# A change to a kernel

A Trainium2 kernel in raw Bass. Each change is traced through the code before it is run; then its result is given, and at the end why.

## The inputs

From the reference program:

~~~python
D_MODEL = 1024
BATCH = 1
SEQ = 512
DEPTH = 2
N_META = 16
POOL_WIDTH = D_MODEL // 2
POOL_WINDOWS = (2, 4, 8, 16)
POOL_GROUPS = len(POOL_WINDOWS)
POOL_GROUP_DIM = POOL_WIDTH // POOL_GROUPS
N_HEADS = 8
QK_NOPE_DIM = 64
QK_ROPE_DIM = 32
QK_HEAD_DIM = QK_NOPE_DIM + QK_ROPE_DIM
V_HEAD_DIM = 64
MLA_WIDTH = N_HEADS * V_HEAD_DIM
KV_LORA_RANK = 256
Q_LORA_RANK = 768
ROPE_THETA = 10000.0
NORM_EPS = 1e-6
Q_BLOCK = 128
MASK_VALUE = -1e30
IN_SPLITS = (POOL_WIDTH, POOL_WIDTH, Q_LORA_RANK, KV_LORA_RANK, QK_ROPE_DIM, MLA_WIDTH, D_MODEL, D_MODEL)
D_IN = sum(IN_SPLITS)
IN_SPLIT_POINTS = tuple(int(v) for v in np.cumsum(IN_SPLITS)[:-1])
DEPTH_2 = 1
N_ATTN_HEADS = 8
SUB_HEAD_DIM = 64
V_HEAD_DIM_2 = 2 * SUB_HEAD_DIM
ATTN_WIDTH = N_ATTN_HEADS * V_HEAD_DIM_2
LAMBDA_BASE = 0.8
LAMBDA_AMP = 0.6
LAMBDA_RATE = 0.3
LRU_WIDTH = 1024
LRU_BLOCKS = 8
LRU_BLOCK_DIM = LRU_WIDTH // LRU_BLOCKS
CONV_WIDTH = 4
CONV_PAD_LEFT = (CONV_WIDTH - 1) // 2
LRU_C = 8.0
def setup_inputs(seed=0):
    out = dict(first_inputs(seed))
    for name, value in second_inputs(seed + 1).items():
        if name != "x":
            out[name + "_2"] = value
    return out
def setup_inputs(seed=0):
    import zlib
    import numpy as np
    out = dict(_drawn_inputs(seed))
    spreads = {}
    factors = {'norm_gain': 3.384,
     'pool_scale': 7.432,
     'q_a_norm_gain': 8.0,
     'kv_a_norm_gain': 8.0,
     'q_norm_gain': 8.0,
     'k_norm_gain': 8.0,
     'b_gates_2': 47.126,
     'q_norm_gain_2': 24.272,
     'k_norm_gain_2': 12.934,
     'attn_subln_gain_2': 109.695,
     'lru_ba_2': 200.0,
     'lru_bi_2': 200.0,
     'norm2_gain_2': 9.779,
     'b_group_router_2': 34.634,
     'b_expert_router_2': 44.8,
     'norm1_gain_2': 3.254,
     'lambda_q1_2': 6.163,
     'lambda_k1_2': 5.797,
     'lambda_k2_2': 5.626,
     'conv_w_2': 27.728,
     'conv_b_2': 64.0,
     'lru_wa_2': 45.512,
     'lru_wi_2': 43.408,
     'lru_lambda_2': 41.824,
     'w_lru_o_2': 8.0}
    for name, (base, spread) in spreads.items():
        noise = np.random.default_rng([zlib.crc32(name.encode()), seed]).standard_normal(out[name].shape)
        drawn = base * np.exp(spread * noise) if base else spread * noise
        out[name] = __import__('jax').numpy.asarray(drawn.astype(out[name].dtype))
    for name, factor in factors.items():
        out[name] = (out[name] * factor).astype(out[name].dtype)
    return out
~~~

## The kernel

This version passes the check below. Parts that the changes do not touch are left out, as marked.

~~~python
import math
from contextlib import ExitStack
import numpy as np
import concourse.bass as bass
from concourse import mybir
from concourse.alu_op_type import AluOpType as ALU
F32 = mybir.dt.float32
I32 = mybir.dt.int32
F32R = mybir.dt.float32r
U32 = mybir.dt.uint32
ACT = mybir.ActivationFunctionType
AX = mybir.AxisListType
P = 128
D = 1024
DC = D // P
SEQ = 512
META = 16
T = META + SEQ
# ... lines 19 to 22 left out
NOPE, ROPE, VD = 64, 32, 64
QK = NOPE + ROPE
QR, KVR = 768, 256
QC, KC = QR // P, KVR // P
POOLW = 512
PG = POOLW // P
# ... lines 29 to 32 left out
PAD = 16
LV = 22
C_U, C_Z, C_Q, C_ROPE, C_ZM, C_GP, C_GM = 0, 512, 1024, 2048, 2080, 2592, 3616
R_L, R_A, R_B, R_R, R_S, R_X, R_M, R_W, R_P, R_Q, R_WT, R_END = (
    0, 80, 400, 720, 800, 824, 904, 968, 1032, 1112, 1176, 1184)
R_V = 1200
R_KEY, R_TOP, R_SLOT = R_A, R_A + 128, R_A + 132
R_SEL, R_TO = (R_B, R_B + 64), (R_B + 128, R_B + 192)
SLOTS = 3
SLOT_F = 4096
# ... lines 43 to 46 left out
K_TIE = K_BD + P
K_LT = K_TIE + 16
K_IOTA = K_LT + P
K_TOKEN = K_IOTA + P
K_FIRST = K_TOKEN + 4
K_ONES = K_FIRST + 16
OVER = 7
# ... lines 54 to 57 left out
S = SEQ
QT = S // P
# ... lines 60 to 65 left out
GROUPS, EPG = 4, 4
EXPERTS = GROUPS * EPG
# ... lines 68 to 111 left out
        self.layer, self.before = None, {}
    def mark(self, sem, label=None, by=1):
        if self.layer == 0:
            self.before.setdefault(sem.name, self.value.get(sem.name, 0))
        self.value[sem.name] = self.value.get(sem.name, 0) + by
        if label is not None:
            assert (sem.name, label, self.layer) not in self.marks, label
            self.marks[sem.name, label, self.layer] = (self.inside and self.inside[0], self.value[sem.name])
# ... lines 120 to 138 left out
    def at(self, sem, label, back=0):
        if self.known is None:
            return 1
        marks = self.known.marks
        if self.layer is not None and back and self.layer == 0:
            return self.known.before[sem.name]
        if self.layer is not None and (sem.name, label, self.layer) in marks:
            return marks[sem.name, label, self.layer - back][1]
        key = (sem.name, label, None)
        loop, v = marks[key if key in marks else (sem.name, label, LAYERS - 1)]
        return self._value(sem.name, loop, v, back)
    def slot(self, label):
        if self.known is None:
            return 0
        slots = self.known.slots
        return next(slots[label, x] for x in (self.layer, None, LAYERS - 1) if (label, x) in slots)
# ... lines 155 to 158 left out
def program(nc, a, out, known=None, debug=None):
    n = Counts(known)
    mark, at, now = n.mark, n.at, n.now
    with ExitStack() as ctx:
# ... lines 163 to 174 left out
        upad, upad_split = sb_split("upad", [P, PG, PAD + T])
        zp, zp_split = sb_split("zp", [P, PG, T])
        latent, latent_split = sb_split("latent", [P, QC + KC, T])
# ... lines 178 to 182 left out
        o, o_split = sb_split("o", [P, PG, T])
        trig, trig_split = sb_split("trig", [P, 2, T])
        const = sb("const", [P, K_TIE])
        ones = sb("ones", [P, P])
        vecs = sb("vecs", [P, LAYERS * LV])
        lv = sb("lv", [P, LV])
        small = sb("small", [P, 16])
# ... lines 190 to 197 left out
        logits = sb("logits", [P, QT, GROUPS + EXPERTS])
        rt = sb("rt", [P, 1, 8])
        rows_of = sb("rows_of", [P, EXPERTS + 1], U32)
# ... lines 201 to 204 left out
        def late(k, count):
            return rope_w[:, k - K_TIE:k - K_TIE + count]
# ... lines 207 to 210 left out
        flat = latent[:, :, :].rearrange("p c t -> p (c t)")
# ... lines 212 to 250 left out
        ident, mask = const[:, K_IDENT:K_IDENT + P], const[:, K_MASK:K_MASK + P]
        xr = hres[:, :, META:T]
        h2 = h[:, :, 0:S]
        inv2 = inv[:, META:T]
        mean_tok, eps_tok, scale_tok = (logits[:, 0, i * QT:(i + 1) * QT] for i in range(3))
        h2_low = [ring_split[:, LOW + c * T:LOW + c * T + S] for c in range(DC)]
        h2_up = [h_split[:, c, 0:S] for c in range(DC)]
        y_up = [latent_split[:, c, 0:S] for c in range(DC)]
        y_low = [zp_split[:, c, 0:S] if c < PG else o_split[:, c - PG, 0:S] for c in range(DC)]
# ... lines 260 to 266 stand in the diff
        v2 = workf[:, 0:QT * D].rearrange("p (j n) -> p j n", j=QT)
        merged = work[:, :, 0:S]
        lru_x = latent
        gelu = [zp[:, c, 0:S] if c < PG else o[:, c - PG, 0:S] for c in range(DC)]
# ... lines 271 to 280 left out
        PAIRS = 16
        x_tok = workf[:, 0:QT * D].rearrange("p (i d) -> p i d", i=QT)
# ... lines 283 to 290 stand in the diff
        kropef_split = krope_split[:, :, :].rearrange("p c t -> p (c t)")
        x_gath = [flat[:, i * D:(i + 1) * D] for i in range(2)]
        x_up = [flat_split[:, 2 * D:3 * D], vflat[:, 0:D]]
# ... lines 294 to 299 left out
        RAW, UPS, HALF_W = 5, 6, SLOT_F // 2
        raw = [ring[:, i * SLOT_F:(i + 1) * SLOT_F] for i in (2, 0, 1)] + [hres[:, :, :].rearrange("p c t -> p (c t)")[:, 0:SLOT_F],
                                                                              qkf[:, 0:SLOT_F]]
# ... lines 303 to 312 stand in the diff
        act_evacuated = sem("act_evacuated")
        dve_evacuated = sem("dve_evacuated")
        act_made = sem("act_made")
        dve_made = sem("dve_made")
        pool_made = sem("pool_made")
        dve_step = sem("dve_step")
# ... lines 319 to 334 left out
        y_zeroed = sem("y_zeroed")
        summed = sem("summed")
        raw_loaded = [sem(f"raw_loaded{i}") for i in range(RAW)]
        w_up_made = sem("w_up_made")
        w_low_made = sem("w_low_made")
        first_half = sem("first_half")
# ... lines 341 to 381 left out
        def rope_weight(of):
            return of[:, :].rearrange("p (k m) -> p k m", k=DC)
# ... lines 384 to 390 stand in the diff
        place2 = dict(zip(GRANULES2, PLACE2))
        def spent_by(name):
# ... lines 393 to 452 left out
        def weight_up(jobs_, i):
            _, name, _ = jobs_[i]
            places = places_up(jobs_)
# ... lines 456 to 482 left out
        granules = [("gate", 0), ("up", 0)]
# ... lines 484 to 487 left out
        def granule_done(i):
            kind, e = granules[i]
            return {"gate": "g", "up": "eu", "down": "y"}[kind], e
        def granule_half(i, half, of):
            k, m = (DC, HID) if granules[i][0] != "down" else (HID // P, D)
            x = up_half[(2 * i + half) % UPS] if of == "up" else \
                (raw_low if of == "low" else raw)[i % RAW][:, half * HALF_W:(half + 1) * HALF_W]
            return x.rearrange("p (k m) -> p k m", m=m)
# ... lines 496 to 501 left out
        def _(sp):
# ... lines 503 to 544 left out
            for i, name in enumerate(("lambda_q1_2", "lambda_k1_2", "lambda_q2_2", "lambda_k2_2")):
                sp.dma_start(lamt[:, i * SUB:(i + 1) * SUB], a[name].to_broadcast([P, SUB])).then_inc(rest_loaded, 16)
# ... lines 547 to 562 left out
            for n.layer in range(LAYERS):
                for i, (name, src) in enumerate(layer_granules(n.layer)):
                    if n.layer or i >= 4:
                        load_granule(i, name, src)
                    if n.layer == LAYERS - 1 and name == "gm2":
# ... lines 568 to 570 left out
                        for x, gains in enumerate(("q_norm_gain_2", "k_norm_gain_2")):
                            sp.dma_start(gain2[:, x, :], a[gains].to_broadcast([P, SUB])).then_inc(const_loaded, 16)
# ... lines 573 to 575 left out
            sp.dma_start(rope_w[:, 0:K_END - K_TIE], a["const"][:, K_TIE:K_END]).then_inc(late_loaded, 16)
# ... lines 577 to 609 left out
            for i, (kind, e) in enumerate(granules):
                slot = i % RAW
                if i == SLOTS:
                    for t in range(QT):
                        sp.wait_ge(act_evacuated, at(act_evacuated, ("h_tok", t)))
                        sp.dma_start(h_rows[t * P:(t + 1) * P, :], h_tok[:, t, :]).then_inc(h_stored, 16)
                if i >= RAW:
# ... lines 617 to 623 stand in the diff
                else:
                    sp.wait_ge(h_stored, 16 * QT)
                    sp.wait_ge(x_in[0], 16)
                sp.dma_start(raw[slot].rearrange("p (k m) -> p k m", k=DC if kind != "down" else HID // P),
                             a[f"w_expert_{kind}_2"][0, e].rearrange("(k p) n -> p k n", p=P))\
                    .then_inc(raw_loaded[slot], 16)
            sp.wait_ge(psum_filled, at(psum_filled, ("y", EXPERTS - 1)))
# ... lines 631 to 637 left out
            for i in range(QT):
                sp.wait_ge(combined, i + 1)
                sp.dma_start(out[0, i * P:(i + 1) * P, :], x_tok[:, i, :]).then_inc(stored, 16)
            sp.wait_ge(stored, 16 * QT)
            if debug is not None:
                sp.wait_ge(dve_evacuated, at(dve_evacuated, ("out2", DC - 1)))
# ... lines 644 to 646 left out
        def _(pe):
# ... lines 648 to 652 left out
            def accumulator(label, reader):
                slot = len(jobs) % ACCS
                if len(jobs) >= ACCS:
                    for x in jobs[-ACCS]:
                        released(*x)
                jobs.append([(label, reader, n.layer)])
                n.slots[label, n.layer] = slot
                return acc[:, slot, :, :]
            def done(ins, label):
                ins.then_inc(psum_filled, 1)
                mark(psum_filled, label)
            def keep_busy(dst, count, moved):
                for _ in range(count):
                    nc.tensor.matmul(dst, ones[:, :], moved, start=True, stop=True)
# ... lines 667 to 674 left out
            def product(label, reader, lhs, rhs, rows_=P, at_row=0, before=None):
                dst = accumulator(label, reader)
                for k, w in enumerate(lhs):
                    if before:
                        before(k)
                    for half in range(2):
                        ins = nc.tensor.matmul(dst[at_row:at_row + rows_, half, 0:HALF], w,
                                               rhs(k)[:, half * HALF:(half + 1) * HALF],
                                               start=(k == 0), stop=(k == len(lhs) - 1),
                                               skip_group_check=True)
                done(ins, label)
            def product_split(label, reader, up, low, before=None):
# ... lines 687 to 693 left out
                for k in range(last + 1):
                    if before:
                        before(k)
                    for half in range(2):
                        c = slice(half * HALF, (half + 1) * HALF)
                        for i, (w, x) in enumerate(((w1, up[k]), (w1, low[k]), (w0, up[k]))):
                            ins = nc.tensor.matmul(dst[0:rows_, half, 0:HALF], w[:, k, :], x[:, c],
                                                   start=(k == 0 and i == 0), stop=(k == last and i == 2),
                                                   skip_group_check=True)
                done(ins, label)
            def first_products():
                dst = [accumulator(("c", c), act_evacuated) for c in range(2)]
                for k in range(DC):
                    pe.wait_ge(dve_made, at(dve_made, ("hlow", k)))
                    for c in range(2):
# ... lines 709 to 711 left out
                        for half in range(2):
                            t = slice(half * HALF, (half + 1) * HALF)
                            for i, (w, x) in enumerate(((w1, h_up[k]), (w1, h_low[k]), (w0, h_up[k]))):
                                ins = nc.tensor.matmul(dst[c][:, half, 0:HALF], w[:, k, :], x[:, t],
                                                       start=(k == 0 and i == 0), stop=(k == DC - 1 and i == 2),
                                                       skip_group_check=True)
# ... lines 718 to 975 left out
            def lx_passes(step):
                for x in range(passes_to[step], passes_to[step + 1]):
# ... lines 978 to 986 left out
                    ins = nc.tensor.matmul(lx_at[-1], w[:, k, :], moved[k], start=x == 0, stop=x == LX_PASSES - 1,
                                           skip_group_check=True)
# ... lines 989 to 1031 left out
            def lru(u):
# ... lines 1033 to 1036 left out
                if d == 0:
                    pe.wait_ge(pool_made, at(pool_made, ("conv", c)))
# ... lines 1039 to 1062 left out
            def router_product(dst, k):
                pe.wait_ge(dve_made, at(dve_made, ("h3", k)))
                r = SPAN * (k % 4)
# ... lines 1066 to 1072 stand in the diff
                for c in range(DC):
                    ins = nc.tensor.transpose(dst[:, c * P:(c + 1) * P], xr[:, c, i * P:(i + 1) * P], ident)
                done(ins, ("x_tok", i))
            for m in range(DC):
                product3(("out2", m), dve_evacuated, m2_up, m2_low,
                         before=(lambda k: pe.wait_ge(dve_made, at(dve_made, ("m2low", k)))) if m == 0 else None)
                if m == DC - 3:
# ... lines 1080 to 1119 stand in the diff
            BANK = {"g": acc[:, 0, 0, :], "eu": acc[:, 0, 1, :], "ht": acc[:, 3, 0, :], "pick": acc[:, 3, 1, :]}
            TWO = {"xt": acc[:, 1, :, :], "y": acc[:, 2, :, :]}
            def turn_tokens(label, source):
# ... lines 1123 to 1132 left out
            def three(dst, up, low, w_up_, w_low_, start, stop):
                for i, (x, w) in enumerate(((up, w_up_), (low, w_up_), (up, w_low_))):
                    ins = nc.tensor.matmul(dst, x, w, start=start and i == 0, stop=stop and i == 2,
                                           skip_group_check=True)
                return ins
            def into_hidden(kind, e):
# ... lines 1139 to 1141 left out
                for half in range(2):
                    pe.wait_ge(w_low_made, 2 * i + half + 1)
# ... lines 1144 to 1147 left out
                    if half == 0:
                        ins.then_inc(first_half, 1)
# ... lines 1150 to 1154 left out
            def out_of_hidden(e):
                i = granule_no["down", e]
                hu, hl = (t.rearrange("p (k s) -> p k s", k=HID // P) for t in (ht_up, ht_low))
                for half in range(2):
                    pe.wait_ge(w_low_made, 2 * i + half + 1)
# ... lines 1160 to 1166 left out
                    if half == 0:
                        ins.then_inc(first_half, 1)
# ... lines 1169 to 1235 left out
                        ins = nc.tensor.matmul(BANK["pick"][:, 0:1], picks[0][:, i, :],
                                               late(K_TOKEN + i, 1), start=(i == 0), stop=(i == QT - 1))
# ... lines 1238 to 1250 left out
        def _(act):
# ... lines 1252 to 1263 left out
            nc.scalar.activation(cosT, krope[NOPE:QK, 1, :], ACT.Sin, scale=-1.0,
                                 bias=small[NOPE:QK, 0:1]).then_inc(act_made, 1)
# ... lines 1266 to 1529 left out
            def result2(label):
                act.wait_ge(psum_filled, at(psum_filled, label))
                return acc[:, n.slot((label)), 0, :]
            def evacuated(ins, label):
                ins.then_inc(act_evacuated, 1)
                mark(act_evacuated, label)
            def made(ins, label):
                ins.then_inc(act_made, 1)
                mark(act_made, label)
            def root2(label, dst, width):
                evacuated(nc.scalar.activation(dst, result2(label), ACT.Sqrt, scale=1.0 / width,
                                               bias=small[:, 1:2]), label)
# ... lines 1542 to 1595 left out
            for s in range(STEPS2):
                if s < len(items2):
# ... lines 1598 to 1602 left out
                    for c in range(2):
                        b = 2 * (s % 2) + c
                        ins = nc.scalar.activation(probs2[s % 3][c], acc[:, slot, c, :], ACT.Exp, scale=SCALE2,
                                                   bias=rt[:, 0, b:b + 1], accum_out=rt[:, 0, 4 + b:5 + b])
# ... lines 1607 to 1630 left out
            for c in range(DC + LAG):
# ... lines 1632 to 1634 left out
                if c >= LAG:
# ... lines 1636 to 1638 left out
                    elif i == 0:
                        act.wait_ge(pool_made, at(pool_made, ("conv", DC - 1)))
# ... lines 1641 to 1644 left out
            for c in range(DC):
                act.wait_ge(pool_made, at(pool_made, ("lgs", c)))
                made(nc.scalar.activation(gelu[c], gelu[c], ACT.Gelu_apprx_tanh), ("gelu", c))
            def lru_gates(u):
# ... lines 1649 to 1658 left out
                evacuated(nc.scalar.activation(tmp[1], acc[:, slot, 1, :], ACT.Tanh, scale=0.5,
                                               bias=half_bias[:, b:b + 1]), ("lru", u))
                act.wait_ge(dve_made, at(dve_made, ("lru_z", u)))
                if u >= 4:
                    act.wait_ge(dve_made, at(dve_made, ("lru_y", lru_units[u - 4][1])))
# ... lines 1664 to 1670 left out
            def lru_upper(c):
                act.wait_ge(dve_made, at(dve_made, ("lru_y", c)))
# ... lines 1673 to 1698 left out
            for x, m in gl_yl[1:]:
                if x == "gl":
                    gate2(("gl", m), DC + m, DC + m)
                    if m > 1:
                        weights2_upper(job_no2["gl", m] + 2)
# ... lines 1704 to 1727 stand in the diff
                                               ACT.Copy), label)
            def gated(tag):
                act.wait_ge(psum_filled, at(psum_filled, ("g", tag)))
                act.wait_ge(dve_evacuated, at(dve_evacuated, ("ht", tag), back=1))
                evacuated(nc.scalar.activation(hid, acc[:, 0, 0, :], ACT.Silu), ("g", tag))
            def results(over, row):
                act.wait_ge(psum_filled, at(psum_filled, ("y", over)))
                act.wait_ge(y_stored, at(y_stored, ("y", over), back=1))
                evacuated(nc.scalar.activation(y_out, acc[:, 2, :, :].rearrange("p a b -> p (a b)"), ACT.Copy),
                          ("y", over))
                act.wait_ge(act_evacuated, at(act_evacuated, ("y", over)))
# ... lines 1739 to 1761 stand in the diff
                    act.wait_ge(psum_filled, at(psum_filled, ("eu", e - 2)))
                evacuated(nc.scalar.activation(x_up[e % 2], acc[:, 1, :, :].rearrange("p a b -> p (a b)"), ACT.Copy),
# ... lines 1764 to 1774 left out
            def expert_out(e):
                act.wait_ge(psum_filled, at(psum_filled, ("y", e)))
                if e:
                    act.wait_ge(y_main, 16 * e)
                evacuated(nc.scalar.activation(y_out, acc[:, 2, :, :].rearrange("p a b -> p (a b)"), ACT.Copy),
# ... lines 1780 to 1790 stand in the diff
                j = 2 * granule_no["gate", e + 1]
                weights_up(j + 2)
                weights_up(j + 3)
# ... lines 1794 to 1808 left out
            act.wait_ge(y_main, 16 * EXPERTS)
# ... lines 1810 to 1821 left out
        def _(dve):
# ... lines 1823 to 1828 left out
            def chain(ins):
                ins.then_inc(dve_step, 1)
                mark(dve_step)
                dve.wait_ge(dve_step, now(dve_step))
            def made(ins, label):
                ins.then_inc(dve_made, 1)
                mark(dve_made, label)
            def evacuated(ins, label):
                ins.then_inc(dve_evacuated, 1)
                mark(dve_evacuated, label)
# ... lines 1839 to 1906 left out
                evacuated(nc.vector.tensor_copy(sin_tok[:, :, half_:], src[:, 1, :, half_:]), "trig")
# ... lines 1908 to 2168 left out
            def result2(label):
                dve.wait_ge(psum_filled, at(psum_filled, label))
                return acc[:, n.slot((label)), 0, :]
# ... lines 2172 to 2348 left out
            for x, m in gl_yl[1:]:
# ... lines 2350 to 2353 left out
                weighed(("yl", m), ("gl", m), m, gate[:, m % 2, 0:S])
                dve.wait_ge(dve_evacuated, at(dve_evacuated, ("yl", m)))
# ... lines 2356 to 2381 stand in the diff
            evacuated(nc.vector.tensor_reduce(logits[:, :, :], src, AX.X, ALU.add), "logits_tok")
            dve.wait_ge(dve_evacuated, at(dve_evacuated, "logits_tok"))
            chain(tt(logits[:, :, :], logits[:, :, :], spread(inv_tok, GROUPS + EXPERTS), ALU.mult))
# ... lines 2385 to 2397 left out
            chain(nc.vector.tensor_reduce(R[:, R_R:R_R + 80], R[:, R_A:R_A + 320].rearrange("p (m j) -> p m j", j=4),
                                          AX.X, ALU.add))
            chain(nc.vector.tensor_reduce(R[:, R_S:R_S + 20], four, AX.X, ALU.max))
            made(tt(r(R_X, 20, 4), four, spread(R[:, R_S:R_S + 20], 4), ALU.subtract), "shifted")
# ... lines 2402 to 2407 stand in the diff
            chain(nc.vector.reciprocal(R[:, R_S:R_S + 20], R[:, R_S:R_S + 20]))
# ... lines 2409 to 2440 stand in the diff
                    dve.wait_ge(psum_filled, at(psum_filled, ("eu", e - 2)))
                evacuated(tt(x_low[e % 2], acc[:, 1, :, :].rearrange("p a b -> p (a b)"), x_up[e % 2].bitcast(F32),
                             ALU.subtract), ("xt", e))
# ... lines 2444 to 2447 left out
            def hidden_low(e):
                dve.wait_ge(act_evacuated, at(act_evacuated, ("ht", e)))
# ... lines 2450 to 2460 stand in the diff
                j = 2 * granule_no["gate", e + 1]
                weights_low(j + 2)
                weights_low(j + 3)
# ... lines 2464 to 2475 left out
            places = r(R_Q, QT, 16)
# ... lines 2477 to 2528 left out
            with dve.If(tiles > 0):
                with dve.Fori(0, tiles) as k:
# ... lines 2531 to 2536 left out
                    dve.wait_ge(psum_filled, at(psum_filled, ("pick", "+")))
                    made(nc.vector.tensor_copy(rows_of[:, 0:1], acc[:, 3, 1, 0:1]), ("rows_of", "+"))
# ... lines 2539 to 2552 left out
        def _(pool):
            nc.gpsimd.memset(vrows2, 0.0).then_inc(pool_step, 1)
            mark(pool_step)
            nc.gpsimd.memset(vrows, 0.0).then_inc(pool_made, 1)
# ... lines 2557 to 2559 left out
            def chain(ins):
                ins.then_inc(pool_step, 1)
                mark(pool_step)
                pool.wait_ge(pool_step, now(pool_step))
# ... lines 2564 to 2579 left out
            def low_part(dst, src, up, of, label):
                pool.wait_ge(act_made, at(act_made, of))
                nc.gpsimd.tensor_tensor(dst, src, up.bitcast(F32), ALU.subtract).then_inc(pool_made, 1)
# ... lines 2583 to 2587 left out
            for n.layer in range(LAYERS):
                pool.wait_ge(square_sum, at(square_sum, "sum", back=1))
                for c in range(1, QC + KC):
# ... lines 2591 to 2602 left out
                    else:
                        ins.then_inc(pool_made, 1)
# ... lines 2605 to 2609 left out
                for g in range(PG):
# ... lines 2611 to 2629 left out
                    ins.then_inc(pool_made, 1)
                    mark(pool_made, ("window", g))
                for i in range(len(JOBS_B)):
                    weights_low_part(JOBS_B, i)
                    if i == 1 and n.layer == LAYERS - 1:
                        nc.gpsimd.memset(o[:, :, 0:META], 0.0).then_inc(pool_made, 1)
# ... lines 2636 to 2641 left out
            def weights2_lower(i):
                label, name, j = JOBS_2[i]
                pool.wait_ge(act_made, at(act_made, ("wup",) + label))
                nc.gpsimd.tensor_tensor(columns2(name, j, ring_split), columns2(name, j), weight2_up(i).bitcast(F32),
                                        ALU.subtract).then_inc(pool_made, 1)
                mark(pool_made, ("wlow",) + label)
            for c in range(DC):
# ... lines 2649 to 2652 left out
                else:
                    pool.wait_ge(pool_made, at(pool_made, ("conv", c - 1)))
# ... lines 2655 to 2664 left out
                nc.gpsimd.tensor_tensor(lru_x[:, c, 0:S], y, z, ALU.add).then_inc(pool_made, 1)
                mark(pool_made, ("conv", c))
            for c in range(DC):
                pool.wait_ge(act_evacuated, at(act_evacuated, ("lg", c)))
                nc.gpsimd.tensor_tensor(gelu[c], gelu[c], inv2, ALU.mult).then_inc(pool_made, 1)
                mark(pool_made, ("lgs", c))
            pool.wait_ge(dve_made, at(dve_made, ("lru_y", DC - 1)))
            chain(nc.gpsimd.memset(padf[:, 0:D], 0.0))
# ... lines 2673 to 2680 stand in the diff
                nc.gpsimd.indirect_dma_start(x_gath[e % 2], None, h_rows,
                                             bass.IndirectOffsetOnAxis(rows_of[:, e:e + 1], 0)).then_inc(x_in[e % 2], 16)
            pool.wait_ge(dve_made, at(dve_made, "over"))
            tiles = pool.value_load(over_i[0:1, 0:1], min_val=0, max_val=OVER)
            with pool.If(tiles > 0):
                with pool.Fori(0, tiles) as k:
                    n.enter("over", k, 1)
                    pool.wait_ge(dve_made, at(dve_made, ("rows_of", "+")))
                    pool.sem_inc(held, 1)
                    nc.gpsimd.indirect_dma_start(x_gath[0], None, h_rows,
                                                 bass.IndirectOffsetOnAxis(rows_of[:, 0:1], 0)).then_inc(x_gathered, 16)
# ... lines 2692 to 2725 left out
~~~

## The check

Each version is built for the chip and then run in the instruction-level simulator with its race detector on. The run must end, and the outputs must be finite and agree with the reference within bounds. A version can fail by a data race, a semaphore race, a deadlock, NaN or inf, wrong values, a read of memory that it has not written, or a refusal by the build. The simulator fills memory that was never written with NaN and refuses most reads of bytes that still belong to an earlier tile. The race detector takes semaphore waits and drains, with what follows from them, as order. Queue order serves between TensorE's matmuls and transposes, except in the row-tile case below; on another engine it does not order a compute instruction's write after an earlier compute instruction's read, whatever the distance. It also counts as data races, when nothing orders them, two engines on one PSUM bank and 32-partition quadrant, reads included; two matmuls from different row tiles of one tiling mode into one bank and quadrant; and two Pool instructions in which different Q7 cores both read or both write the same 16 partitions, the cores being counted from each operand's start partition. A wait on an engine's compute instruction covers its earlier compute instructions. Most reads of SBUF or PSUM bytes last written under another tensor's name are refused, padding included.

## Change 1, to the kernel above

~~~diff
--- before.py
+++ after.py
@@ -260,7 +260,7 @@
         m2_up = [qk_split[:, c, 0:S] for c in range(DC)]
         m2_low = [work_split[:, c, 0:S] for c in range(DC)]
         logits_row = v[:, 0, :]
-        squared_tok = [flat[:, i * D:(i + 1) * D] for i in range(QT)]
+        squared2 = [latent[:, c, 0:S] for c in range(DC)]
         inv_tok = rt[:, 0, 0:QT]
         q2, k2 = qk[:, 0:DC, 0:S], qk[:, DC:, 0:S]
         workf = work[:, :, :].rearrange("p c t -> p (c t)")
@@ -283,8 +283,9 @@
         h_tok = qkf[:, 0:QT * D].rearrange("p (i d) -> p i d", i=QT)
         returned = qkf[:, 0:8 * D].rearrange("p (i d) -> p i d", i=8)
         zpf = zp[:, :, :].rearrange("p c t -> p (c t)")
-        picks = [trig[:, :, :].rearrange("p c t -> p (c t)")[:, i * 512:(i + 1) * 512]
-                 .rearrange("p (i s) -> p i s", i=QT) for i in range(2)]
+        picks, picks_whole = ([x[:, :, :].rearrange("p c t -> p (c t)")[:, i * 512:(i + 1) * 512]
+                               .rearrange("p (i s) -> p i s", i=QT) for i in range(2)] for x in (trig, trig_split))
+        R_whole = o_split[:, :, :].rearrange("p c t -> p (c t)")
         vtok = v[:, :, :].rearrange("p c t -> p (c t)")
         flat_split = latent_split[:, :, :].rearrange("p c t -> p (c t)")
         kropef = krope[:, :, :].rearrange("p c t -> p (c t)")
@@ -303,10 +304,11 @@
         raw_low = [ring_split[:, i * SLOT_F:(i + 1) * SLOT_F] for i in (2, 0, 1)] \
             + [x[:, :, :].rearrange("p c t -> p (c t)")[:, 0:SLOT_F] for x in (hres_split, qk_split)]
         h_halves, qk_halves = (x[:, :, :].rearrange("p c t -> p (c t)") for x in (h_split, qk_split))
-        up_half = [h_halves[:, 0:HALF_W], h_halves[:, HALF_W:2 * HALF_W],
-                   qk_halves[:, DC * T:DC * T + HALF_W], qk_halves[:, DC * T + HALF_W:DC * T + 2 * HALF_W],
+        up_half = [qk_halves[:, DC * T:DC * T + HALF_W], qk_halves[:, DC * T + HALF_W:DC * T + 2 * HALF_W],
                    zp_split[:, :, :].rearrange("p c t -> p (c t)")[:, 0:HALF_W],
-                   upad_split[:, :, :].rearrange("p c t -> p (c t)")[:, 0:HALF_W]]
+                   upad_split[:, :, :].rearrange("p c t -> p (c t)")[:, 0:HALF_W],
+                   h_halves[:, 0:HALF_W], h_halves[:, HALF_W:2 * HALF_W]]
+        EARLY_SPLITS = 4
         R = o[:, :, :].rearrange("p c t -> p (c t)")
         acc = ctx.enter_context(nc.psum_tensor("acc", [P, ACCS, 2, 512], F32))
         psum_filled = sem("psum_filled")
@@ -384,7 +386,7 @@
         GRANULES2 = ([f"{x}{i}" for x in ("q", "k", "v", "lx", "lg") for i in range(4)]
                      + ["lru0", "ga0", "ao0", "ga1", "ao1", "ga2", "lru1", "ao2", "ga3", "ao3", "gl0", "lo0", "gl1",
                         "lo1", "gl2", "lo2", "gl3", "lo3", "xo0", "xo1", "xo2", "xo3"])
-        PLACE2 = [0, 1, 2, 3] * 5 + [0, 1, 2, 3, 1, 2, 0, 3, 1, 2, 3, 0, 1, 2, 3, 0, 1, 2, 3, 0, 1, 2]
+        PLACE2 = [0, 1, 2, 3] * 5 + [0, 1, 2, 3, 1, 2, 0, 3, 1, 2, 3, 0, 1, 2, 0, 3, 1, 2, 0, 1, 3, 2]
         WIDE = 2 * P
         COLS2 = {f"{x}{i}": 1024 * j + WIDE * i
                  for j, x in enumerate(("q", "k", "v", "lx", "lg", "ga", "gl")) for i in range(4)}
@@ -617,7 +619,7 @@
                     label = granule_done(i - RAW)
                     sp.wait_ge(psum_filled, at(psum_filled, label))
                 elif slot < SLOTS:
-                    sp.wait_ge(psum_filled, at(psum_filled, (("gl", DC - 1), ("out2", 5), ("out2", DC - 1))[slot]))
+                    sp.wait_ge(psum_filled, at(psum_filled, (("gl", DC - 1), ("out2", 3), ("out2", DC - 1))[slot]))
                 elif slot == SLOTS:
                     sp.wait_ge(psum_filled, at(psum_filled, ("x_tok", QT - 1)))
                     sp.wait_ge(dve_made, at(dve_made, ("h3", DC - 1)))
@@ -1066,7 +1068,7 @@
                 return nc.tensor.matmul(dst[r:r + GROUPS + EXPERTS, 0, :], router[:, k, :], h2[:, k, :], start=(k < 4),
                                         stop=(k >= 4), skip_group_check=True)
             def x_turn(i):
-                dst = accumulator(("x_tok", i), dve_evacuated if i < QT - 1 else act_evacuated)
+                dst = accumulator(("x_tok", i), act_evacuated)
                 dst = dst.rearrange("p a b -> p (a b)")
                 if i == 0:
                     pe.wait_ge(dve_evacuated, at(dve_evacuated, ("out2", DC - 1)))
@@ -1080,40 +1082,49 @@
                     to_logits = accumulator("logits", dve_evacuated)
                     for k in range(4):
                         router_product(to_logits, k)
-            x_turn(0)
             for k in range(4, DC):
                 ins = router_product(to_logits, k)
             done(ins, "logits")
-            x_turn(1)
+            def norm_sums():
+                dst = accumulator("ss_2", act_evacuated)
+                pe.wait_ge(pool_made, at(pool_made, "norm_sum"))
+                pe.wait_ge(act_made, at(act_made, ("sq2", DC - 1)))
+                for i in range(QT):
+                    for x in (squared2[0], squared2[DC - 1]):
+                        ins = nc.tensor.matmul(dst[:, 0, i:i + 1], x[:, i * P:(i + 1) * P], ones[:, 0:1],
+                                               start=x is squared2[0], stop=x is not squared2[0])
+                done(ins, "ss_2")
+            def h_turn(i):
+                dst = accumulator(("h_tok", i), act_evacuated).rearrange("p a b -> p (a b)")
+                for c in range(DC):
+                    ins = nc.tensor.transpose(dst[:, c * P:(c + 1) * P], h2[:, c, i * P:(i + 1) * P], ident)
+                done(ins, ("h_tok", i))
+            norm_sums()
+            h_turn(0)
             dst = accumulator("logits_tok", dve_evacuated)
             pe.wait_ge(dve_evacuated, at(dve_evacuated, "logits"))
             for i in range(QT):
                 ins = nc.tensor.transpose(dst[:, 0, i * P:(i + 1) * P], logits_row[:, i * P:(i + 1) * P], ident)
             done(ins, "logits_tok")
-            x_turn(2)
-            x_turn(3)
+            for i in range(1, QT):
+                h_turn(i)
             for i in range(QT):
-                dst = accumulator(("h_tok", i), act_evacuated).rearrange("p a b -> p (a b)")
-                for c in range(DC):
-                    ins = nc.tensor.transpose(dst[:, c * P:(c + 1) * P], h2[:, c, i * P:(i + 1) * P], ident)
-                done(ins, ("h_tok", i))
+                x_turn(i)
+            dst = accumulator("places", dve_evacuated)
+            keep_busy(dst[:, 1, 0:256], 2, const[:, 0:256])
             pe.wait_ge(dve_made, at(dve_made, "chosen"))
-            dst = accumulator("places", dve_evacuated)
-            chosen = R[:, R_M:R_M + 64]
-            for i in range(QT):
-                for j in range(i + 1):
-                    lhs = late(K_LT, P) if j == i else ones[:, :]
-                    nc.tensor.matmul(dst[:, 0, 16 * i:16 * i + 16], lhs, chosen[:, 16 * j:16 * j + 16],
-                                     start=(j == 0), stop=(j == i))
-            for j in range(QT):
-                ins = nc.tensor.matmul(dst[:, 0, 64:80], ones[:, :], chosen[:, 16 * j:16 * j + 16],
-                                       start=(j == 0), stop=(j == QT - 1))
+            chosen = R[:, R_M:R_M + 80]
+            for shift in range(QT + 1):
+                ins = nc.tensor.matmul(dst[:, 0, 16 * shift:80], ones[:, :] if shift else late(K_LT, P),
+                                       chosen[:, 0:80 - 16 * shift], start=(shift == 0), stop=(shift == QT),
+                                       skip_group_check=True)
             done(ins, "places")
             dst = accumulator("rows_of", dve_evacuated)
             for j in range(2):
                 pe.wait_ge(dve_made, at(dve_made, ("pick", j)))
                 for i in range(QT):
-                    ins = nc.tensor.matmul(dst[:, 0, 0:EXPERTS], picks[j][:, i, :], R[:, R_TO[j] + 16 * i:R_TO[j] + 16 * i + 16],
+                    ins = nc.tensor.matmul(dst[:, 0, 0:EXPERTS], picks_whole[j][:, i, :],
+                                           R_whole[:, R_TO[j] + 16 * i:R_TO[j] + 16 * i + 16],
                                            start=(j == 0 and i == 0), stop=(j == 1 and i == QT - 1))
             done(ins, "rows_of")
             drained()
@@ -1704,24 +1715,49 @@
                 else:
                     weights2_upper(job_no2["yl", m] + 2)
                     merged2_upper(m)
+            def weights_up(j):
+                if j >= 2 * len(granules):
+                    return
+                i, half = divmod(j, 2)
+                if half == 0:
+                    act.wait_ge(raw_loaded[i % RAW], 16 * (i // RAW + 1))
+                if j < 2:
+                    act.wait_ge(dve_made, at(dve_made, ("lru_y", DC - 1)))
+                elif j == 2:
+                    act.wait_ge(psum_filled, at(psum_filled, ("yl", DC - 1)))
+                elif j == 3:
+                    act.wait_ge(y_zeroed, 16 * OVER)
+                elif j < UPS:
+                    act.wait_ge(psum_filled, at(psum_filled, "logits"))
+                    act.wait_ge(psum_filled, at(psum_filled, ("h_tok", QT - 1)))
+                elif j >= UPS and half:
+                    act.wait_ge(psum_filled, at(psum_filled, granule_done((j - UPS) // 2)))
+                elif j >= UPS:
+                    act.wait_ge(first_half, (j - UPS) // 2 + 1)
+                nc.scalar.activation(granule_half(i, half, "up"), granule_half(i, half, "raw"), ACT.Copy)\
+                    .then_inc(w_up_made, 1)
             for m in range(DC):
                 weights2_upper(job_no2["out2", m] + 2)
-            nc.scalar.activation(small[:, 14:15], small[:, 1:2], ACT.Sqrt)
+                if m >= 3 and m - 3 < EARLY_SPLITS:
+                    weights_up(m - 3)
+                act.wait_ge(dve_evacuated, at(dve_evacuated, ("out2", m)))
+                made(nc.scalar.activation(squared2[m], xr[:, m, :], ACT.Square), ("sq2", m))
+                if m == DC - 2:
+                    nc.scalar.activation(small[:, 14:15], small[:, 1:2], ACT.Sqrt)
             def both(label):
                 act.wait_ge(psum_filled, at(psum_filled, label))
                 return acc[:, n.slot((label)), :, :].rearrange("p a b -> p (a b)")
+            act.wait_ge(psum_filled, at(psum_filled, "ss_2"))
+            evacuated(nc.scalar.activation(inv_tok, acc[:, n.slot(("ss_2")), 0, 0:QT], ACT.Sqrt, scale=1.0 / D,
+                                           bias=small[:, 1:2]), "ss_2")
+            act.wait_ge(dve_made, at(dve_made, "inv_tok"))
             for i in range(QT):
-                made(nc.scalar.activation(squared_tok[i], both(("x_tok", i)), ACT.Square, accum_out=inv_tok[:, i:i + 1]), ("sq2", i))
-            act.wait_ge(act_made, at(act_made, ("sq2", QT - 1)))
-            made(nc.scalar.activation(inv_tok, inv_tok, ACT.Sqrt, scale=1.0 / D, bias=small[:, 1:2]), "ss_2")
-            evacuated(nc.scalar.activation(x_tok[:, QT - 1, :], both(("x_tok", QT - 1)), ACT.Copy), ("x_tok", QT - 1))
+                evacuated(nc.scalar.activation(h_tok[:, i, :], both(("h_tok", i)), ACT.Copy, scale=inv_tok[:, i:i + 1]),
+                          ("h_tok", i))
+            for i in range(QT):
+                evacuated(nc.scalar.activation(x_tok[:, i, :], both(("x_tok", i)), ACT.Copy), ("x_tok", i))
             act.wait_ge(dve_made, at(dve_made, "shifted"))
             made(nc.scalar.activation(R[:, R_X:R_X + 80], R[:, R_X:R_X + 80], ACT.Exp), "shares")
-            for i in range(QT):
-                if i == 0:
-                    act.wait_ge(dve_made, at(dve_made, "inv_tok"))
-                evacuated(nc.scalar.activation(h_tok[:, i, :], both(("h_tok", i)), ACT.Copy, scale=inv_tok[:, i:i + 1]),
-                          ("h_tok", i))
             def turned(label):
                 act.wait_ge(psum_filled, at(psum_filled, label))
                 evacuated(nc.scalar.activation(x_exp, acc[:, 1, :, :].rearrange("p a (k s) -> p (a k) s", s=P),
@@ -1739,23 +1775,6 @@
                 act.sem_inc(held, 1)
                 act.dma_start(y_rows[bass.ds(row, P), :], y_out).then_inc(y_stored, 16)
                 mark(y_stored, ("y", over), 16)
-            def weights_up(j):
-                if j >= 2 * len(granules):
-                    return
-                i, half = divmod(j, 2)
-                if half == 0:
-                    act.wait_ge(raw_loaded[i % RAW], 16 * (i // RAW + 1))
-                if j < 2:
-                    act.wait_ge(psum_filled, at(psum_filled, "logits"))
-                    act.wait_ge(psum_filled, at(psum_filled, ("h_tok", QT - 1)))
-                elif j == 5:
-                    act.wait_ge(y_zeroed, 16 * OVER)
-                elif j >= UPS and half:
-                    act.wait_ge(psum_filled, at(psum_filled, granule_done((j - UPS) // 2)))
-                elif j >= UPS:
-                    act.wait_ge(first_half, (j - UPS) // 2 + 1)
-                nc.scalar.activation(granule_half(i, half, "up"), granule_half(i, half, "raw"), ACT.Copy)\
-                    .then_inc(w_up_made, 1)
             def expert_turned(e):
                 act.wait_ge(psum_filled, at(psum_filled, ("xt", e)))
                 if e >= 2:
@@ -1780,11 +1799,9 @@
                           ("y", e))
                 act.wait_ge(act_evacuated, at(act_evacuated, ("y", e)))
                 act.dma_start(y_rows[e * P:(e + 1) * P, :], y_out).then_inc(y_main, 16)
-            for j in range(4):
+            for j in range(EARLY_SPLITS, UPS):
                 weights_up(j)
             expert_turned(0)
-            for j in range(4, 6):
-                weights_up(j)
             expert_turned(1)
             expert_gated(0)
             for e in range(EXPERTS - 1):
@@ -2356,26 +2373,29 @@
                 made(tt(merged[:, m, :], merged[:, m, :], gate[:, m % 2, 0:S], ALU.add), ("mg2", m))
                 weights2_lower(job_no2["yl", m] + 2)
                 merged2_lower(m)
+            def weights_low(j):
+                i, half = divmod(j, 2)
+                dve.wait_ge(w_up_made, j + 1)
+                nc.vector.tensor_tensor(granule_half(i, half, "low"), granule_half(i, half, "raw"),
+                                        granule_half(i, half, "up").bitcast(F32), ALU.subtract).then_inc(w_low_made, 1)
             for m in range(DC):
                 evacuated(stt(out=xr[:, m, :], in0=result2(("out2", m)), scalar=0.5, in1=xr[:, m, :],
                               op0=ALU.mult, op1=ALU.add), ("out2", m))
                 dve.wait_ge(dve_evacuated, at(dve_evacuated, ("out2", m)))
                 made(ts(h2[:, m, :], xr[:, m, :], vec2[:, V_N2 + m:V_N2 + m + 1], None, ALU.mult), ("h3", m))
                 weights2_lower(job_no2["out2", m] + 2)
+                if m >= 3 and m - 3 < EARLY_SPLITS:
+                    weights_low(m - 3)
+                if m == DC - 2:
+                    nc.vector.memset(R[:, R_M + 64:R_M + 80], 0.0)
+                    nc.vector.memset(rows_of[:, EXPERTS:], 0)
             def r(at_, *dims):
                 x = R[:, at_:at_ + math.prod(dims)]
                 return x if len(dims) == 1 else x.rearrange("p (a b) -> p a b", a=dims[0])
             def spread(x, count):
                 return x.unsqueeze(2).to_broadcast([P, x.shape[1], count])
             evacuated(nc.vector.tensor_copy(logits_row, result2("logits")), "logits")
-            def x_copy(i):
-                dve.wait_ge(act_made, at(act_made, ("sq2", i)))
-                slot = n.slot(("x_tok", i))
-                evacuated(nc.vector.tensor_copy(x_tok[:, i, :], acc[:, slot, :, :].rearrange("p a b -> p (a b)")),
-                          ("x_tok", i))
-            for i in range(QT - 1):
-                x_copy(i)
-            dve.wait_ge(act_made, at(act_made, "ss_2"))
+            dve.wait_ge(act_evacuated, at(act_evacuated, "ss_2"))
             made(nc.vector.reciprocal(inv_tok, inv_tok), "inv_tok")
             dve.wait_ge(dve_made, at(dve_made, "inv_tok"))
             src = result2("logits_tok").rearrange("p (i g n) -> p i n g", i=QT, g=4)[:, :, 0:GROUPS + EXPERTS, :]
@@ -2402,6 +2422,25 @@
             chain(ts(R[:, R_R:R_R + 16], R[:, R_R:R_R + 16], 0.5, None, ALU.is_lt))
             chain(ts(R[:, R_R + 16:R_R + 80], R[:, R_R + 16:R_R + 80], 1.5, None, ALU.is_lt))
             made(tt(r(R_M, 16, 4), r(R_R + 16, 16, 4), spread(R[:, R_R:R_R + 16], 4), ALU.mult), "chosen")
+            ids = late(K_FIRST, 16).unsqueeze(1).to_broadcast([P, QT, 16])
+            chain(tt(r(R_KEY, QT, 16), r(R_M, QT, 16), ids, ALU.mult))
+            chain(nc.vector.tensor_reduce(R[:, R_TOP:R_TOP + 4], r(R_KEY, QT, 16), AX.X, ALU.max))
+            chain(tt(r(R_SEL[0], QT, 16), r(R_KEY, QT, 16), spread(R[:, R_TOP:R_TOP + 4], 16), ALU.is_equal))
+            chain(tt(R[:, R_SEL[1]:R_SEL[1] + 64], R[:, R_M:R_M + 64], R[:, R_SEL[0]:R_SEL[0] + 64], ALU.subtract))
+            by_choice = [P, 2, QT, 16]
+            chain(tt(R_whole[:, R_TO[0]:R_TO[0] + 128].rearrange("p (j i e) -> p j i e", j=2, i=QT),
+                     R[:, R_SEL[0]:R_SEL[0] + 128].rearrange("p (j i e) -> p j i e", j=2, i=QT),
+                     late(K_TOKEN, 4).unsqueeze(1).unsqueeze(3).to_broadcast(by_choice), ALU.mult))
+            src = result2("places")
+            chain(tt(r(R_KEY, 2, 64), r(R_SEL[0], 2, 64), src[:, 0:64].unsqueeze(1).to_broadcast([P, 2, 64]), ALU.mult))
+            chain(nc.vector.tensor_reduce(R[:, R_SLOT:R_SLOT + 8], r(R_KEY, 8, 16), AX.X, ALU.add))
+            def pick(dst, place):
+                iota = late(K_IOTA, P).unsqueeze(1).to_broadcast([P, QT, P])
+                return tt(dst, iota, place.to_broadcast([P, QT, P]), ALU.is_equal)
+            for j in range(2):
+                made(pick(picks_whole[j], R[:, R_SLOT + 4 * j:R_SLOT + 4 * j + 4].unsqueeze(2)), ("pick", j))
+            evacuated(nc.vector.tensor_copy(R[:, R_P:R_P + 80], src[:, 0:80]), "places")
+            evacuated(nc.vector.tensor_copy(rows_of[:, 0:EXPERTS], result2("rows_of")[:, 0:EXPERTS]), "rows_of")
             dve.wait_ge(act_made, at(act_made, "shares"))
             chain(tt(R[:, R_X + 16:R_X + 80], R[:, R_X + 16:R_X + 80], R[:, R_R + 16:R_R + 80], ALU.mult))
             chain(nc.vector.tensor_reduce(R[:, R_S:R_S + 20], r(R_X, 20, 4), AX.X, ALU.add))
@@ -2409,32 +2448,8 @@
             chain(tt(r(R_S + 4, 4, 4), r(R_S + 4, 4, 4), spread(R[:, R_S:R_S + 4], 4), ALU.mult))
             chain(tt(r(R_W, 16, 4), r(R_X + 16, 16, 4), spread(R[:, R_S + 4:R_S + 20], 4), ALU.mult))
             chain(tt(R[:, R_W:R_W + 64], R[:, R_W:R_W + 64], R[:, R_M:R_M + 64], ALU.mult))
-            ids = late(K_FIRST, 16).unsqueeze(1).to_broadcast([P, QT, 16])
-            chain(tt(r(R_KEY, QT, 16), r(R_M, QT, 16), ids, ALU.mult))
-            chain(nc.vector.tensor_reduce(R[:, R_TOP:R_TOP + 4], r(R_KEY, QT, 16), AX.X, ALU.max))
-            chain(tt(r(R_SEL[0], QT, 16), r(R_KEY, QT, 16), spread(R[:, R_TOP:R_TOP + 4], 16), ALU.is_equal))
-            chain(tt(R[:, R_SEL[1]:R_SEL[1] + 64], R[:, R_M:R_M + 64], R[:, R_SEL[0]:R_SEL[0] + 64], ALU.subtract))
-            tokens = spread(late(K_TOKEN, 4), 16)
-            for j in range(2):
-                chain(tt(r(R_TO[j], QT, 16), r(R_SEL[j], QT, 16), tokens, ALU.mult))
-            src = result2("places")
-            evacuated(nc.vector.tensor_copy(R[:, R_P:R_P + 80], src[:, 0:80]), "places")
-            dve.wait_ge(dve_evacuated, at(dve_evacuated, "places"))
-            def pick(dst, place):
-                iota = late(K_IOTA, P).unsqueeze(1).to_broadcast([P, QT, P])
-                return tt(dst, iota, place.to_broadcast([P, QT, P]), ALU.is_equal)
-            for j in range(2):
-                chain(tt(R[:, R_KEY:R_KEY + 64], R[:, R_SEL[j]:R_SEL[j] + 64], R[:, R_P:R_P + 64], ALU.mult))
-                chain(nc.vector.tensor_reduce(R[:, R_SLOT + 4 * j:R_SLOT + 4 * j + 4], r(R_KEY, QT, 16), AX.X, ALU.add))
-                made(pick(picks[j], R[:, R_SLOT + 4 * j:R_SLOT + 4 * j + 4].unsqueeze(2)), ("pick", j))
-            evacuated(nc.vector.tensor_copy(rows_of[:, 0:EXPERTS], result2("rows_of")[:, 0:EXPERTS]), "rows_of")
-            dve.wait_ge(dve_evacuated, at(dve_evacuated, "rows_of"))
-            made(nc.vector.memset(rows_of[:, EXPERTS:], 0), "rows_of")
-            def weights_low(j):
-                i, half = divmod(j, 2)
-                dve.wait_ge(w_up_made, j + 1)
-                nc.vector.tensor_tensor(granule_half(i, half, "low"), granule_half(i, half, "raw"),
-                                        granule_half(i, half, "up").bitcast(F32), ALU.subtract).then_inc(w_low_made, 1)
+            for j in range(EARLY_SPLITS, UPS):
+                weights_low(j)
             def expert_low(e):
                 dve.wait_ge(act_evacuated, at(act_evacuated, ("xt", e)))
                 if e >= 2:
@@ -2450,11 +2465,7 @@
                 if e:
                     dve.wait_ge(psum_filled, at(psum_filled, ("y", e - 1)))
                 evacuated(tt(ht_low, acc[:, 3, 0, :], ht_up.bitcast(F32), ALU.subtract), ("ht", e))
-            for j in range(4):
-                weights_low(j)
             expert_low(0)
-            for j in range(4, 6):
-                weights_low(j)
             expert_low(1)
             expert_hidden(0)
             for e in range(EXPERTS - 1):
@@ -2673,8 +2684,17 @@
             for k in range(OVER):
                 pool.dma_start(y_rows[(EXPERTS + k) * P:(EXPERTS + k + 1) * P, :], padf[:, 0:D])\
                     .then_inc(y_zeroed, 16)
+            for c in range(1, DC - 1):
+                if c == 1:
+                    pool.wait_ge(act_made, at(act_made, ("sq2", 0)))
+                pool.wait_ge(act_made, at(act_made, ("sq2", c)))
+                ins = nc.gpsimd.tensor_tensor(squared2[0], squared2[0], squared2[c], ALU.add)
+                if c < DC - 2:
+                    chain(ins)
+            ins.then_inc(pool_made, 1)
+            mark(pool_made, "norm_sum")
             pool.wait_ge(h_stored, 16 * QT)
-            pool.wait_ge(dve_made, at(dve_made, "rows_of"))
+            pool.wait_ge(dve_evacuated, at(dve_evacuated, "rows_of"))
             for e in range(EXPERTS):
                 if e >= 2:
                     pool.wait_ge(psum_filled, at(psum_filled, ("xt", e - 2)))
~~~

### Trace

1. The hunks in order.
 - `squared_tok` becomes `squared2` = `latent[:, c, 0:S]`.
 - `picks_whole` (trig_split) and `R_whole` (o_split) are new names.
 - `up_half` is reordered: two qk upper halves, zp, upad, then h. `EARLY_SPLITS = 4`.
 - The `PLACE2` tail changes. SP's wait for slot 1 moves from ("out2", 5) to ("out2", 3).
 - PE: `x_turn` is read by ACT; `norm_sums` and `h_turn` are new; the "places" product becomes five shifted matmuls.
 - ACT: `weights_up` moves up and runs inside the out2 loop, with `squared2`, "ss_2", h_tok and x_tok copies.
 - DVE: `weights_low` moves up, two memsets join the loop, `x_copy` goes, and routing moves ahead of the "shares" wait.
 - Pool: six adds into `squared2[0]`, then "norm_sum"; the gather waits on dve_evacuated "rows_of".

2. PLACE2. Does slot 1 (`ring` slot 0) load over a live granule? The new tail gives gl2→0, lo2→3, gl3→1, lo3→2, xo0→0, xo1→1, xo2→3, xo3→2. If a place is 2048 columns, ring slot 0 is places 0 and 1. Their last users are then xo0 and xo1, which serve out2 0 to 3. The wait on ("out2", 3) fits; the old tail had xo1 and xo2 there and waited for 5. Places 2 and 3 end with xo3, covered by ("out2", 7). The definition of the place width is left out.

3. Early splits. At m = 3 ACT runs `weights_up(0)`, at m = 6 `weights_up(3)`. Before j = 0 ACT has waited for dve_evacuated ("out2", 2), which covers all yl products and earlier DVE work. The destination is qk from column 8·528 = 4224, while `m2_up` stops at 4224: disjoint. j = 2 writes zp after ("yl", 7), the last `y_low` reader. j = 3 writes upad after `y_zeroed` 16·7. j = 4, 5 write h after "logits" and ("h_tok", 3), which read h2. For j = 6, `first_half` 1 means granule 0 half 0, in the same `up_half` entry 0. These waits match.

4. Could those splits deadlock? ACT at m = 5 waits for raw_loaded[1], which needs psum_filled ("out2", 3). By then `weights2_upper` for out2 7 is already issued, so PE can go on. No cycle appears.

5. Norm sums. Square m = 0..7 is written after dve_evacuated ("out2", m). Pool adds c = 1..6, each waiting for ("sq2", c) and chained except the last, which raises pool_made. PE waits for "norm_sum" and ("sq2", 7), then sums chunks 0 and 7 into columns i = 0..3 of one bank. Each group closes before the next opens, so the start of column 1 clearing the bank's bits is harmless; the Trainium skill's PSUM page states that bits and not data are cleared. `x_gath` later overwrites latent 0..2047, but only after "rows_of", which follows all of this.

6. Accumulators, taken as four slots: out2_5, logits, out2_6, out2_7, ss_2, h0, logits_tok, h1, h2, h3, x0..x3, places, rows_of. h2 waits for ss_2's ACT read and places for x0's ACT copy. ACT copies h0..h3 and x0..x3 before it waits for "shifted", and DVE reaches "shifted" without ACT's shares. No cycle.

7. Places arithmetic. Shift 0 writes columns 0..79 with the K_LT weights; shift s adds ones over 16s..79 from `chosen[:, 0:80-16s]`. Block i thus gets its own prefix plus blocks 0..i-1. Block 4 (64..79) gets K_LT times columns 64..79, plus blocks 3..0. Those columns are R 968..983, zeroed by the memset at m = 6 under name `o`. R_W lies there too but is written after "places" has been read. The values are right.

8. Names. `R_whole` 528..655 is written by DVE under o_split and read by PE under o_split; `picks_whole` likewise under trig_split. R_KEY takes 2·64 columns, 80..207, ending where R_TOP starts at 208; R_SLOT is 212..219. The `src` operand is the one PSUM input. Closed.

9. The moved DVE routing block: which waits went with the old order? Old order: `made(... "chosen")`, `dve.wait_ge(act_made, ... "shares")`, then several `chain(...)` calls, and only then `chain(tt(r(R_KEY, QT, 16), r(R_M, QT, 16), ids, ALU.mult))`. Each `chain` waits on dve_step, and a wait on a later DVE instruction covers the earlier write of R_M. New order: `made(tt(r(R_M, 16, 4), ...), "chosen")` is followed at once by the `ids` view and that same `chain(tt(r(R_KEY, ...), r(R_M, ...), ...))`.

10. Does anything order that read after the write? `made` only does `then_inc(dve_made, 1)` and `mark`; it does not wait. `chain` waits after its own instruction, not before. `ids` is an access pattern and emits nothing. The last dve_step wait before it belongs to the `is_lt` on R_R + 16..79, which precedes the "chosen" write. So R columns 904..967 are written by one Vector instruction and read by the next with no semaphore or drain between. The Trainium skill's VectorE page says the pipeline drain does not make a same-engine read after write safe, and reports stale reads without a semaphore. The detector takes only waits and drains as order outside TensorE. PE's wait for "chosen" orders PE alone.

11. Remaining places. The next read of R_M (R_SEL[1]) comes after chains and is covered. ("pick", j) follows the chained R_SLOT. The rows_of memset precedes many chains, and Pool's wait on dve_evacuated "rows_of" covers it. The moved copy into R_P is followed by chains before the unseen tail.

12. Weighing. Step 10's unordered pair stands on every schedule, since both instructions are always issued back to back; no other fault was found. The forecast is a data race on R_M between the "chosen" multiply and the R_KEY multiply.

Verdict before the run: it fails with a data race (chance of passing: 12 in 100).

### Result

The version failed with a data race.

~~~text
RaceCondition: Single-core race (core 0)
READ(o) without proper synchronization with prior op WRITE(o) which is DVE instruction #1496, but this READ is only synchronized with DVE instructions through #1495.
Prior Instruction I-18747 : DVE TensorTensor wait:S[dve_step]>=535 out=[dt.float32@o_set+904:[[2112, 128], [1, 64]]] in=[dt.float32@o_set+736:[[2112, 128], [1, 64]], dt.float32@o_set+720:[[2112, 128], [1, 16], [0, 4]]] op=AluOpType.mult  update:S[dve_made]++1
Current Instruction I-18748 : DVE TensorTensor out=[dt.float32@o_set+80:[[2112, 128], [1, 64]]] in=[dt.float32@o_set+904:[[2112, 128], [1, 64]], dt.float32@rope_w_set+276:[[768, 128], [0, 4], [1, 16]]] op=AluOpType.mult  update:S[dve_step]++1
~~~

## Trying a fix

Steps 9 and 10 found it: write #1496 is the "chosen" multiply at o+904 (R_M), and the R_KEY multiply at o+80 reads it, ordered only through #1495. The reader needs a wait on dve_made "chosen"; the other printed same-engine reads in the moved block have theirs.

~~~diff
--- before.py
+++ after.py
@@ -2423,4 +2423,5 @@
             chain(ts(R[:, R_R + 16:R_R + 80], R[:, R_R + 16:R_R + 80], 1.5, None, ALU.is_lt))
             made(tt(r(R_M, 16, 4), r(R_R + 16, 16, 4), spread(R[:, R_R:R_R + 16], 4), ALU.mult), "chosen")
+            dve.wait_ge(dve_made, at(dve_made, "chosen"))
             ids = late(K_FIRST, 16).unsqueeze(1).to_broadcast([P, QT, 16])
             chain(tt(r(R_KEY, QT, 16), r(R_M, QT, 16), ids, ALU.mult))
~~~

The added wait stands between the write of R_M and its first Vector read, and later Vector reads inherit it. It counts an increment already issued on the same queue, so it adds no deadlock and changes no semaphore count. The remaining risk is a second fault behind the first, above all in the early splits, the latent squares or a left-out consumer of R_P or the picks; the printed waits for these match. Chance of passing: 84 in 100.

The patched version passed the check.

The patched version passed in the simulator; it was not run on a chip. The wait cures the fault: the read now follows the completed write. It is no wider than needed and keeps the whole change. The pass does not prove each other hunk alone, and the try's remark on left-out consumers was a guess.

## Why change 1 failed

The deciding rule is the check's: only waits and drains order one Vector instruction's read after another's write. `made` gives an increment and no wait, and `chain` waits after its own instruction, so neither helps a reader placed directly behind `made`. Before the change, the `chain` calls behind the "shares" wait protected the pair. The Trainium skill's VectorE page agrees that the pipeline drain does not make such a read safe, so a chip is exposed too. Its stale reads were measured for other access shapes; this pair was not run on a chip.

The trace in hindsight. The forecast was right, and by the real cause. Steps 9 and 10 decided it.

Step 3 is false in one number: "`m2_up` stops at 4224". The last chunk ends at 7·528 + 512 = 4208. The new halves start at 8·528 = 4224, so the disjointness stands.

Step 2 rested on a guessed place width and step 6 on an assumed four accumulator slots; both definitions are left out.

The patched version passed with one added wait. For the simulator, that shows no second fault in what steps 2 to 8 and 11 examined: early splits, `PLACE2`, norm sums, shifted places product and renamed views. It tests none of them alone.

To carry over. To carry over, in the case of a moved block: when a block of Vector instructions is moved up, check the Vector instructions now before it: if one writes what the block reads, a wait that covers that write (on it or on a later Vector instruction, directly or through another engine's signal) or an explicit drain must stand between the two. The waits that ordered the pair may have stayed behind with the instructions once in between.
